# A change to a kernel

A Trainium2 kernel in Tile for eight cores. Each change is traced through the code before it is run; then its result is given, and at the end why.

## The inputs

From the reference program:

~~~python
D_MODEL = 1024
BATCH = 1
SEQ = 4096
DEPTH = 1
CHUNK = 64
Q_BLOCK = 128
FOX_HEADS = 8
FOX_HEAD_DIM = 64
FOX_WIDTH = FOX_HEADS * FOX_HEAD_DIM
RET_HEADS = 4
RET_HEAD_DIM = 128
RET_WIDTH = RET_HEADS * RET_HEAD_DIM
D_MIX = FOX_WIDTH + RET_WIDTH
SPLIT_SIZES = [FOX_WIDTH, FOX_WIDTH, FOX_WIDTH, FOX_WIDTH, FOX_HEADS, RET_WIDTH, RET_WIDTH, RET_WIDTH, RET_WIDTH]
D_IN = sum(SPLIT_SIZES)
ROPE_BASE = 10000.0
NORM_EPS = 1e-6
GN_EPS = 1e-5
kernel_name = "hybrid_fox_retention_block"
_drawn_inputs = setup_float32
def setup_float32(seed: int = 0) -> dict:
    key = jax.random.key(0)
    kx, kg1, kin, kfb, kout, kg2 = jax.random.split(key, 6)
    x = jax.random.normal(kx, (BATCH, SEQ, D_MODEL), jnp.float32)
    pre_norm_gain = 1.0 + 0.02 * jax.random.normal(kg1, (DEPTH, D_MODEL), jnp.float32)
    w_in = jax.random.normal(kin, (DEPTH, D_MODEL, D_IN), jnp.float32) * (D_MODEL ** -0.5)
    fox_forget_bias = jnp.linspace(1.0, 6.0, FOX_HEADS, dtype=jnp.float32)[None, :] + 0.01 * jax.random.normal(kfb, (DEPTH, FOX_HEADS), jnp.float32)
    w_out = jax.random.normal(kout, (DEPTH, D_MIX, D_MODEL), jnp.float32) * (D_MIX ** -0.5)
    post_norm_gain = 1.0 + 0.02 * jax.random.normal(kg2, (DEPTH, D_MODEL), jnp.float32)
    return {"x": x, "pre_norm_gain": pre_norm_gain, "w_in": w_in, "fox_forget_bias": fox_forget_bias, "w_out": w_out, "post_norm_gain": post_norm_gain}
def setup_float32(seed=0):
    import zlib
    import numpy as np
    out = dict(_drawn_inputs(seed))
    spreads = {}
    factors = {}
    for name, (base, spread) in spreads.items():
        noise = np.random.default_rng([zlib.crc32(name.encode()), seed]).standard_normal(out[name].shape)
        drawn = base * np.exp(spread * noise) if base else spread * noise
        out[name] = __import__('jax').numpy.asarray(drawn.astype(out[name].dtype))
    for name, factor in factors.items():
        out[name] = (out[name] * factor).astype(out[name].dtype)
    return out
def setup_inputs():
    return {k: jnp.asarray(v).astype(jnp.bfloat16) for k, v in setup_float32(0).items()}
~~~

## The kernel

This version passes the check below.

~~~python
import numpy as np
import ml_dtypes
import concourse.bass as bass
import concourse.tile as tile
from concourse import mybir
from concourse.libnrt import (
    PhysicalAddress,
    get_dma_mask_from_physical,
    logical_to_physical_core_id,
)
from concourse.kernels.custom_comms.mesh import (
    tile_mesh_allgather_device,
    tile_mesh_alltoall_device,
)
BF = mybir.dt.bfloat16
F32 = mybir.dt.float32
ACT = mybir.ActivationFunctionType
ALU = mybir.AluOpType
AX = mybir.AxisListType
GROUPS = [list(range(8))]
NP_BF = ml_dtypes.bfloat16
AXES = ("core_a", "core_b", "hbm")
VW = 68
def input_shard_spec():
    return {"x": (None, AXES, None)}
def _tables():
    lg = np.log1p(-np.exp(np.linspace(np.log(1.0 / 32), np.log(1.0 / 512), 4)))
    inv = 1.0 / (10000.0 ** (np.arange(64) / 64.0))
    ang = np.arange(4096)[:, None] * inv[None, :]
    cos, sin = np.cos(ang), np.sin(ang)
    rope = np.stack([cos, -sin, sin], 1).reshape(8, 4, 128, 3, 64).transpose(0, 2, 1, 3, 4)
    rope = np.ascontiguousarray(rope.reshape(8, 128, 768)).astype(NP_BF)
    i = np.arange(128)
    sc = 128.0 ** -0.5
    dec = np.zeros((128, 4, 4, 128))
    for h in range(4):
        for d in range(4):
            m = np.exp(lg[h] * np.abs(128 * d + i[None, :] - i[:, None]))
            if d == 0:
                m = m * ((i[:, None] // 64) <= (i[None, :] // 64))
            dec[:, h, d, :] = m * sc
    dec = dec.reshape(128, 2048).astype(NP_BF)
    loc = np.arange(512)
    qdec = np.exp(lg[:, None] * (loc[None, :] + 1.0))
    qdec = np.broadcast_to(qdec.reshape(1, 2048), (128, 2048)).astype(NP_BF)
    kdec = np.exp(lg[None, None, :] * (511.0 - (np.arange(4)[None, :, None] * 128 + i[:, None, None]))) * sc
    kdec = kdec.reshape(128, 16).astype(np.float32)
    wst = np.zeros((8, 8, 4))
    for r in range(8):
        for s in range(r):
            wst[r, s] = np.exp(lg * 512.0 * (r - 1 - s))
    wst = np.broadcast_to(wst.reshape(8, 1, 32), (8, 128, 32)).astype(np.float32)
    tri = (i[:, None] <= i[None, :]).astype(NP_BF)
    ident = np.eye(128).astype(NP_BF)
    neg = np.where(i[:, None] > i[None, :], -1e30, 0.0).astype(NP_BF)
    ones = np.ones((128, 128)).astype(NP_BF)
    blk = np.zeros((128, 2))
    blk[:64, 0] = 1
    blk[64:, 1] = 1
    cst = np.concatenate([tri, ident, neg, ones, blk.astype(NP_BF)], axis=1)
    return rope, dec, np.ascontiguousarray(qdec), kdec, np.ascontiguousarray(wst), cst
def kernel(tc, ins, outs):
    nc = tc.nc
    out = outs[0]
    rope_np, dec_np, qdec_np, kdec_np, wst_np, cst_np = _tables()
    rope_d = nc.inline_tensor(rope_np, name="ropetab")
    dec_d = nc.inline_tensor(dec_np, name="dectab")
    qdec_d = nc.inline_tensor(qdec_np, name="qdectab")
    kdec_d = nc.inline_tensor(kdec_np, name="kdectab")
    wst_d = nc.inline_tensor(wst_np, name="wsttab")
    cst_d = nc.inline_tensor(cst_np, name="csttab")
    x = ins["x"][0]
    w_in = ins["w_in"][0].rearrange("(k p) c -> p k c", p=128)
    w_out = ins["w_out"][0].rearrange("(k p) c -> p k c", p=128)
    pid = nc.sync.partition_id()
    from contextlib import ExitStack
    with ExitStack() as es:
        cp = es.enter_context(tc.sbuf_pool(name="const", bufs=1))
        wk = es.enter_context(tc.sbuf_pool(name="work", bufs=2))
        pp = es.enter_context(tc.sbuf_pool(name="pt", bufs=3))
        ps_s = es.enter_context(tc.psum_pool(name="ps_s", bufs=2))
        ps_a = es.enter_context(tc.psum_pool(name="ps_a", bufs=1))
        ps_g = es.enter_context(tc.psum_pool(name="ps_g", bufs=2))
        def T(name, shape, dt=BF, tag="", bufs=None):
            return cp.tile(shape, dt, name=name, tag=tag or name, bufs=bufs)
        xin = T("xin", [128, 4, 1024])
        cst = T("cst", [128, 514])
        g1b = T("g1b", [128, 1024])
        nc.scalar.dma_start(out=cst[:, 0:256], in_=cst_d[:, 0:256])
        for t in range(4):
            nc.sync.dma_start(out=xin[:, t, :], in_=x[t * 128:(t + 1) * 128, :])
        nc.scalar.dma_start(out=g1b[:], in_=ins["pre_norm_gain"][0:1, :].broadcast_to([128, 1024]))
        nc.scalar.dma_start(out=cst[:, 256:514], in_=cst_d[:, 256:514])
        tri, ident, neg, ones = cst[:, 0:128], cst[:, 128:256], cst[:, 256:384], cst[:, 384:512]
        def wload(name, c0, n, eng):
            t = T(name, [128, 8, n], tag="w" if n == 512 else "", bufs=4 if n == 512 else None)
            for k in ((0, 4), (4, 8)) if name == "wfv" else ((0, 8),):
                eng.dma_start(out=t[:, k[0]:k[1]], in_=w_in[:, k[0]:k[1], c0:c0 + n])
            return t
        wfv = wload("wfv", 1024, 512, nc.sync)
        wff = wload("wff", 2048, 8, nc.gpsimd)
        fbb = T("fbb", [128, 8])
        nc.gpsimd.dma_start(out=fbb[:], in_=ins["fox_forget_bias"][0:1, :].broadcast_to([128, 8]))
        wfk = wload("wfk", 512, 512, nc.sync)
        wfq = wload("wfq", 0, 512, nc.sync)
        wrk = wload("wrk", 2568, 512, nc.sync)
        rope = T("rope", [128, 4, 3, 64])
        nc.sync.dma_start(out=rope[:], in_=rope_d[bass.ds(pid, 1)].rearrange("o p (t c d) -> p (o t) c d", t=4, c=3))
        kdec = T("kdec", [128, 4, 4], F32)
        nc.sync.dma_start(out=kdec[:], in_=kdec_d[:, :].rearrange("p (t h) -> p t h", t=4))
        wst = T("wst", [128, 8, 4], F32)
        nc.sync.dma_start(out=wst[:], in_=wst_d[bass.ds(pid, 1)].rearrange("o p (r h) -> p (o r) h", r=8))
        wrv = wload("wrv", 3080, 512, nc.sync)
        wrq = wload("wrq", 2056, 512, nc.sync)
        dec = T("dec", [128, 4, 512])
        nc.sync.dma_start(out=dec[:], in_=dec_d[:, :].rearrange("p (h c) -> p h c", h=4))
        qdec = T("qdec", [128, 4, 512])
        nc.sync.dma_start(out=qdec[:], in_=qdec_d[:, :].rearrange("p (h c) -> p h c", h=4))
        wfz = wload("wfz", 1536, 512, nc.sync)
        wrz = wload("wrz", 3592, 512, nc.sync)
        wo = T("wo", [128, 8, 1024])
        nc.sync.dma_start(out=wo[:], in_=w_out)
        g2b = T("g2b", [128, 1024])
        nc.sync.dma_start(out=g2b[:], in_=ins["post_norm_gain"][0:1, :].broadcast_to([128, 1024]))
        mhalf = T("mhalf", [128, 16], F32)
        nc.vector.memset(mhalf[:], -0.5)
        def rsqrt(o, i, n):
            nc.gpsimd.tensor_tensor(out=o, in0=i, in1=mhalf[:, 0:n], op=ALU.pow)
        I32 = mybir.dt.int32
        def rsqrt_dve(o, i, n):
            yi = wk.tile([128, 4], I32, name="rsq_i")[:, 0:n]
            ya = wk.tile([128, 4], F32, name="rsq_a")[:, 0:n]
            yb = wk.tile([128, 4], F32, name="rsq_b")[:, 0:n]
            nc.vector.tensor_scalar(yi, i.bitcast(I32), 1, None, op0=ALU.logical_shift_right)
            nc.vector.tensor_scalar(yi, yi, -1, 0x5F3759DF, op0=ALU.mult, op1=ALU.add)
            y = yi.bitcast(F32)
            for it in range(3):
                nc.vector.tensor_tensor(out=ya, in0=y, in1=y, op=ALU.mult)
                nc.vector.scalar_tensor_tensor(out=yb, in0=ya, scalar=-0.5, in1=i, op0=ALU.mult, op1=ALU.mult)
                dst = o if it == 2 else y
                nc.vector.scalar_tensor_tensor(out=dst, in0=yb, scalar=1.5, in1=y, op0=ALU.add, op1=ALU.mult)
        ENG = mybir.EngineType
        es.enter_context(tc.manual_schedule(engines={ENG.PE, ENG.Activation, ENG.DVE, ENG.Pool}))
        xT = T("xT", [128, 8, 512])
        KT = T("KT", [128, 8, 512])
        QT = T("QT", [128, 8, 512])
        nc.gpsimd.memset(QT[64:128].rearrange("p r c -> p (r c)").bitcast(F32), 0.0)
        v_send = T("v_send", [128, 8, 4, VW], tag="vsz")
        one32 = T("one32", [128, 32], F32)
        nc.vector.memset(one32[:], 1.0)
        pf = ps_a.tile([128, 4, 8], F32, name="acc0")
        nc.vector.memset(pf[:], 0.0)
        warm = T("warm", [128, 1], F32)
        nc.scalar.activation(warm[:], one32[:, 0:1], ACT.Square)
        ring = {"wide": True, "n": 0}
        def gtile(shape, dt=F32):
            ring["n"] += 1
            if ring["wide"] and ring["n"] % 2:
                return ps_s.tile(shape, dt, name="st")
            return ps_g.tile(shape, dt, name="g")
        def proj_mm(p, w, t, ks=range(8)):
            for k in ks:
                nc.tensor.matmul(p[:], lhsT=xT[:, k, t * 128:(t + 1) * 128], rhs=w[:, k, :], start=(k == 0), stop=(k == 7))
        def proj_nat(w, t):
            p = gtile([128, 512], F32)
            proj_mm(p, w, t)
            return p
        def norm_stat(t):
            ssq = wk.tile([128, 1], F32, name="ssq", bufs=4)
            if t != 1:
                sq = wk.tile([128, 1024], BF, name="sq", bufs=1)
                nc.scalar.activation(sq[:], xin[:, t, :], ACT.Square, accum_out=ssq[:])
            else:
                sqv = wk.tile([128, 1024], BF, name="y")
                nc.vector.scalar_tensor_tensor(out=sqv[:], in0=xin[:, t, :], scalar=1.0, in1=xin[:, t, :], op0=ALU.mult, op1=ALU.mult, accum_out=ssq[:])
            return ssq
        def norm_rstd(ssq):
            ms = wk.tile([128, 1], F32, name="ms", bufs=4)
            nc.vector.tensor_scalar(ms[:], ssq[:], 1.0 / 1024, 1e-6, op0=ALU.mult, op1=ALU.add)
            rstd = wk.tile([128, 1], F32, name="rstd", bufs=4)
            rsqrt(rstd[:], ms[:], 1)
            return rstd
        def norm_scale(t, rstd):
            xs = wk.tile([128, 1024], BF, name="xs")
            nc.vector.scalar_tensor_tensor(out=xs[:], in0=xin[:, t, :], scalar=rstd[:], in1=g1b[:], op0=ALU.mult, op1=ALU.mult)
            return xs
        def norm_tr(t, xs):
            pt = gtile([128, 8, 128], BF)
            for k in range(8):
                nc.tensor.transpose(pt[:, k, :], xs[:, k * 128:(k + 1) * 128], ident)
            nc.scalar.copy(out=xT[:, :, t * 128:(t + 1) * 128], in_=pt[:])
        def v_tile(t):
            for k in range(8):
                nc.tensor.matmul(pf[:, t, :], lhsT=xT[:, k, t * 128:(t + 1) * 128], rhs=wff[:, k, :], start=False, stop=(k == 7), skip_group_check=True)
            p = proj_nat(wfv, t)
            nc.vector.tensor_copy(out=v_send[:, :, t, 0:64], in_=p[:].rearrange("p (h d) -> p h d", h=8))
        sqs = [norm_stat(t) for t in (0, 1, 2, 3)]
        rstds = [norm_rstd(q) for q in sqs[:2]]
        xs0 = norm_scale(0, rstds[0])
        xs1 = norm_scale(1, rstds[1])
        rstds += [norm_rstd(q) for q in sqs[2:]]
        norm_tr(0, xs0)
        norm_tr(1, xs1)
        xs2 = norm_scale(2, rstds[2])
        v_tile(0)
        norm_tr(2, xs2)
        xs3 = norm_scale(3, rstds[3])
        norm_tr(3, xs3)
        nc.gpsimd.memset(v_send[:, :, :, 64:VW], 1.0)
        nc.gpsimd.memset(KT[64:128].rearrange("p r c -> p (r c)").bitcast(F32), 0.0)
        nc.gpsimd.memset(KT[64:66, :, :], 1.0)
        for t in range(1, 4):
            v_tile(t)
        fl = T("fl", [128, 4, 8], F32)
        nc.vector.tensor_tensor(out=fl[:], in0=pf[:], in1=fbb[:].unsqueeze(1).broadcast_to([128, 4, 8]), op=ALU.add)
        fa = T("fa", [128, 32], F32)
        flf = fl[:].rearrange("p t h -> p (t h)")
        nc.scalar.activation(fa[:], flf, ACT.Abs)
        fe = T("fe", [128, 32], F32)
        nc.scalar.activation(fe[:], fa[:], ACT.Exp, scale=-1.0)
        fln = T("fln", [128, 32], F32)
        nc.scalar.activation(fln[:], fe[:], ACT.Ln, bias=1.0)
        logf = T("logf", [128, 4, 8], F32)
        nc.vector.scalar_tensor_tensor(out=logf[:].rearrange("p t h -> p (t h)"), in0=flf, scalar=0.0, in1=fln[:], op0=ALU.min, op1=ALU.subtract)
        lf_th = logf[:].rearrange("p t h -> p h t")
        nc.vector.tensor_copy(out=v_send[:, :, :, 65], in_=lf_th)
        nc.vector.tensor_tensor(out=v_send[:, :, :, 66], in0=lf_th, in1=v_send[:, :, :, 65], op=ALU.subtract)
        Vr = T("Vr", [128, 32, VW])
        tile_mesh_alltoall_device(tc, Vr[:].rearrange("p (r t) c -> p r (t c)", r=8), v_send[:].rearrange("p r t c -> p r (t c)"), replica_groups=GROUPS)
        for which, w in ((1, wfk), (0, wfq)):
            qk_send = T(f"qk_send{which}", [64, 8, 512], tag="big", bufs=2)
            for m in range(4):
                p = gtile([128, 512], F32)
                for k in range(8):
                    nc.tensor.matmul(p[:], lhsT=w[:, k, m * 128:(m + 1) * 128], rhs=xT[:, k, :], start=(k == 0), stop=(k == 7))
                sc = 1.0 if which else 0.125
                nc.scalar.activation(qk_send[:, 2 * m, :], p[0:64, :], ACT.Copy, scale=sc)
                nc.vector.tensor_scalar(qk_send[:, 2 * m + 1, :], p[64:128, :], sc, None, op0=ALU.mult)
            tile_mesh_alltoall_device(tc, (KT if which else QT)[0:64], qk_send[:], replica_groups=GROUPS)
        qT = T("qT", [128, 4, 512])
        kT = T("kT", [128, 4, 512])
        kd = T("kd", [128, 4, 512], tag="kdz")
        rv = T("rv", [128, 4, 512])
        def rope_mul(which, t, p):
            pb = wk.tile([128, 4, 2, 64], BF, name="pb")
            nc.scalar.copy(out=pb[:].rearrange("p h c d -> p (h c d)"), in_=p[:])
            a = wk.tile([128, 4, 2, 64], BF, name="rota")
            bb = wk.tile([128, 4, 2, 64], BF, name="rotb")
            nc.vector.tensor_tensor(out=a[:].rearrange("p h c d -> p (h c) d"), in0=pb[:].rearrange("p h c d -> p (h c) d"), in1=rope[:, t, 0:1, :].broadcast_to([128, 8, 64]), op=ALU.mult)
            for c in range(2):
                nc.vector.tensor_tensor(out=bb[:, :, c, :], in0=pb[:, :, 1 - c, :], in1=rope[:, t, 1 + c:2 + c, :].broadcast_to([128, 4, 64]), op=ALU.mult)
            rot = wk.tile([128, 512], BF, name="rot")
            nc.vector.tensor_tensor(out=rot[:], in0=a[:].rearrange("p h c d -> p (h c d)"), in1=bb[:].rearrange("p h c d -> p (h c d)"), op=ALU.add)
            if which:
                for h in range(4):
                    nc.vector.tensor_scalar(kd[:, t, h * 128:(h + 1) * 128], rot[:, h * 128:(h + 1) * 128], kdec[:, t, h:h + 1], None, op0=ALU.mult)
            return rot
        def ret_tr(which, t, rot, eng):
            pt = gtile([128, 4, 128], BF)
            for h in range(4):
                nc.tensor.transpose(pt[:, h, :], rot[:, h * 128:(h + 1) * 128], ident)
            dst = (kT if which else qT)[:, :, t * 128:(t + 1) * 128]
            if eng == "act":
                nc.scalar.copy(out=dst, in_=pt[:])
            else:
                nc.vector.tensor_copy(out=dst, in_=pt[:])
        pn = ps_a.tile([128, 3, 32], F32, name="acc0")
        hl = T("hl", [128, 2, 32])
        rows = T("rows", [64, 128])
        negc = T("negc", [128, 32], F32)
        cg = T("cg", [128, 32], F32)
        def c_mm():
            pc = gtile([128, 2, 32], F32)
            nc.vector.memset(pc[:], 0.0)
            for a, m in ((0, tri), (1, ones)):
                for c in (65, 66):
                    nc.tensor.matmul(pc[:, a, :], lhsT=m, rhs=Vr[:, :, c], start=False, stop=(c == 66), skip_group_check=True)
            cc = T("cc", [128, 2, 32], F32)
            nc.vector.tensor_copy(out=cc[:], in_=pc[:])
            incl = T("incl", [128, 32], F32)
            nc.vector.tensor_tensor_scan(out=incl[:], data0=one32[:], data1=cc[:, 1, :], initial=0.0, op0=ALU.mult, op1=ALU.add)
            nc.vector.tensor_tensor(out=cg[:], in0=incl[:], in1=cc[:, 1, :], op=ALU.subtract)
            nc.vector.tensor_tensor(out=cg[:], in0=cg[:], in1=cc[:, 0, :], op=ALU.add)
            nc.vector.tensor_scalar(negc[:], cg[:], -1.0, None, op0=ALU.mult)
        def qk_prod(r):
            prod = wk.tile([64, 2, 512], BF, name="xs")
            nc.vector.tensor_tensor(out=prod[:], in0=QT[0:64, r:r + 2, :], in1=KT[0:64, r:r + 2, :], op=ALU.mult)
            return prod
        def qk_norm_mm(col, r, prod):
            for i in range(8):
                nc.tensor.matmul(pn[:, col, 4 * r + i:4 * r + i + 1], lhsT=prod[:, i // 4, (i % 4) * 128:(i % 4 + 1) * 128], rhs=ones[0:64, 0:1], start=False, stop=True, skip_group_check=True)
        def r_rows():
            rr = T("rr", [128, 32], F32)
            nc.vector.tensor_tensor(out=rr[:], in0=cg[:], in1=pn[:, 0, :], op=ALU.subtract)
            nc.vector.tensor_copy(out=hl[:, 0, :], in_=rr[:])
            nc.vector.tensor_tensor(out=hl[:, 1, :], in0=rr[:], in1=hl[:, 0, :], op=ALU.subtract)
        def r_put():
            pr = gtile([64, 128], BF)
            nc.tensor.transpose(pr[:], hl[:].rearrange("p a j -> p (a j)"), ident)
            nc.vector.tensor_copy(out=rows[:], in_=pr[:])
            for a in range(2):
                nc.sync.dma_start(
                    out=QT[64 + a:65 + a].rearrange("o r (t i) -> o (r t) i", t=4),
                    in_=rows[32 * a:32 * a + 32, :])
        e_all = T("e_all", [128, 8, 512], tag="w", bufs=4)
        prev = None
        for t in range(4):
            rot = rope_mul(1, t, proj_nat(wrk, t))
            if prev is not None:
                ret_tr(1, t - 1, prev, "dve")
            prev = rot
            p = proj_nat(wrv, t)
            nc.scalar.copy(out=rv[:, t, :], in_=p[:])
        pe = ps_a.tile([128, 4, 128], F32, name="acc1")
        nc.vector.memset(pe[:], 0.0)
        nc.vector.memset(pn[:], 0.0)
        def e_mm():
            for t in range(4):
                for h in range(4):
                    nc.tensor.matmul(pe[:, h, :], lhsT=kd[:, t, h * 128:(h + 1) * 128], rhs=rv[:, t, h * 128:(h + 1) * 128], start=False, stop=(t == 3), skip_group_check=True)
            e_send = T("e_send", [128, 512])
            nc.scalar.copy(out=e_send[:], in_=pe[:].rearrange("p h d -> p (h d)"))
            tile_mesh_allgather_device(tc, e_all[:], e_send[:], "R p f -> S p R f", replica_groups=GROUPS)
        p = proj_nat(wrq, 0)
        ret_tr(1, 3, prev, "act")
        e_mm()
        rot = rope_mul(0, 0, p)
        c_mm()
        p = proj_nat(wrq, 1)
        ret_tr(0, 0, rot, "act")
        pr0 = qk_prod(0)
        pr2 = qk_prod(2)
        qk_norm_mm(0, 0, pr0)
        qk_norm_mm(0, 2, pr2)
        pr4 = qk_prod(4)
        pr6 = qk_prod(6)
        rot = rope_mul(0, 1, p)
        p = proj_nat(wrq, 2)
        qk_norm_mm(0, 4, pr4)
        qk_norm_mm(0, 6, pr6)
        r_rows()
        ret_tr(0, 1, rot, "act")
        rot = rope_mul(0, 2, p)
        r_put()
        p = proj_nat(wrq, 3)
        ret_tr(0, 2, rot, "act")
        rot3 = rope_mul(0, 3, p)
        ring["wide"] = False
        o_recvs = [None] * 4
        def units(b):
            solo, pairs = [], []
            for j in range(32):
                rj, tj = divmod(j, 4)
                rm = rj if tj <= b else rj + 1
                if rm > 7:
                    continue
                (solo if rm < 4 else pairs).append((j, rm))
            us = [[(j, rm, 0)] for j, rm in solo]
            for i in range(0, len(pairs), 2):
                us.append([(j, rm, 4 * a) for a, (j, rm) in enumerate(pairs[i:i + 2])])
            return us
        def attention(b):
            acc0 = ps_a.tile([128, 4, 65], F32, name="acc0")
            acc1 = ps_a.tile([128, 4, 65], F32, name="acc1")
            nc.vector.memset(acc0[:], 0.0)
            nc.vector.memset(acc1[:], 0.0)
            accs = (acc0, acc1)
            pend = []
            def av(unit, P):
                for j, rm, off in unit:
                    sh = off if rm < 4 else off - 4
                    for r in range(rm, 8):
                        c0 = (r + sh) * 128
                        nc.tensor.matmul(accs[r // 4][:, r % 4, :], lhsT=P[:, c0:c0 + 128], rhs=Vr[:, j, 0:65], start=False, stop=(j == 4 * r + b), skip_group_check=True)
            def qk(unit):
                st = ps_s.tile([128, 1024], F32, name="st")
                P = pp.tile([128, 1024], BF, name="P")
                for j, rm, off in unit:
                    rj, tj = divmod(j, 4)
                    sh = off if rm < 4 else off - 4
                    lhs = KT[:, rj, tj * 128:(tj + 1) * 128]
                    for hf in range(2):
                        r0, r1 = max(rm, 4 * hf), 4 * hf + 4
                        if r0 >= r1:
                            continue
                        diag = tj == b and r0 <= rj < r1
                        nc.tensor.matmul(st[:, (r0 + sh) * 128:(r1 + sh) * 128], lhsT=lhs, rhs=QT[:, r0:r1, b * 128:(b + 1) * 128], start=True, stop=not diag, skip_group_check=True)
                        if diag:
                            nc.tensor.matmul(st[:, (rj + sh) * 128:(rj + sh + 1) * 128], lhsT=ident, rhs=neg, start=False, stop=True, skip_group_check=True)
                for j, rm, off in unit:
                    sh = off if rm < 4 else off - 4
                    c0, c1 = (rm + sh) * 128, (8 + sh) * 128
                    nc.scalar.activation(P[:, c0:c1], st[:, c0:c1], ACT.Exp, bias=negc[:, j:j + 1])
                return P
            for u in units(b):
                P = qk(u)
                pend.append((u, P))
                if len(pend) > 2:
                    av(*pend.pop(0))
                yield sum(8 - rm for _, rm, _ in u) * 102
            for i, a in enumerate(pend):
                if i < len(pend) - 1:
                    av(*a)
                    yield 300
                else:
                    av(*a)
            o_send = wk.tile([128, 8, 64], BF, name="o_send")
            for hf in range(2):
                rec = wk.tile([128, 4], F32, name="rec")
                nc.vector.reciprocal(rec[:], accs[hf][:, :, 64])
                nc.vector.tensor_tensor(out=o_send[:, 4 * hf:4 * hf + 4, :], in0=accs[hf][:, :, 0:64], in1=rec[:].unsqueeze(2).broadcast_to([128, 4, 64]), op=ALU.mult)
            o_recv = T(f"o_recv{b}", [128, 8, 64])
            tile_mesh_alltoall_device(tc, o_recv[:], o_send[:], replica_groups=GROUPS)
            o_recvs[b] = o_recv
        szr = T("szr", [128, 4, 512], tag="kdz")
        szf = T("szf", [128, 4, 512], tag="vsz")
        mixT = T("mixT", [128, 8, 512], tag="w", bufs=4)
        scd = T("scd", [128, 4, 1280], tag="p12")
        soff = (0, 512, 896, 1152)
        qg = T("qg", [128, 4, 512])
        ew = e_all
        def gate(w, g, t):
            p = gtile([128, 512], F32)
            proj_mm(p, w, t, range(0, 4))
            yield ("mid", 1050)
            proj_mm(p, w, t, range(4, 8))
            th = wk.tile([128, 512], BF, name="th")
            nc.scalar.activation(th[:], p[:], ACT.Tanh, scale=0.5)
            nc.vector.scalar_tensor_tensor(out=g[:, t, :], in0=th[:], scalar=1.0, in1=p[:], op0=ALU.add, op1=ALU.mult)
            yield 1050
        def to_mixT(src, e0, t):
            pt = gtile([128, 4, 128], BF)
            for h in range(4):
                nc.tensor.transpose(pt[:, h, :], src[:, h * 128:(h + 1) * 128], ident)
            nc.vector.tensor_copy(out=mixT[:, e0:e0 + 4, t * 128:(t + 1) * 128], in_=pt[:])
        def ret_out(t, res):
            p = gtile([128, 4, 128], F32)
            nc.vector.memset(p[:], 0.0)
            for h in range(4):
                for a in range(t + 1):
                    nc.tensor.matmul(p[:, h, :], lhsT=scd[:, h, soff[a] + (t - a) * 128:soff[a] + (t - a + 1) * 128], rhs=rv[:, a, h * 128:(h + 1) * 128], start=False, stop=False, skip_group_check=True)
                nc.tensor.matmul(p[:, h, :], lhsT=qg[:, h, t * 128:(t + 1) * 128], rhs=ew[:, 0, h * 128:(h + 1) * 128], start=False, stop=True, skip_group_check=True)
                if h == 1:
                    yield ("mid", (t + 2) * 130)
            oret = wk.tile([128, 4, 128], F32, name="oret")
            nc.vector.tensor_copy(out=oret[:], in_=p[:])
            st6 = wk.tile([128, 4, 6], F32, name="st6")
            mv = wk.tile([128, 4, 2], F32, name="mv")
            for h in range(4):
                nc.vector.bn_stats(st6[:, h, :], oret[:, h, :])
            for h in range(4):
                nc.vector.bn_aggr(mv[:, h, :], st6[:, h, :])
            ve = wk.tile([128, 4], F32, name="ve")
            nc.vector.tensor_scalar(ve[:], mv[:, :, 1], 1.0, 1e-5, op0=ALU.mult, op1=ALU.add)
            rs = wk.tile([128, 4], F32, name="rs")
            rsqrt_dve(rs[:], ve[:], 4)
            on = wk.tile([128, 512], BF, name="on")
            for h in range(4):
                nc.vector.tensor_scalar(on[:, h * 128:(h + 1) * 128], oret[:, h, :], mv[:, h, 0:1], rs[:, h:h + 1], op0=ALU.subtract, op1=ALU.mult)
            mr = wk.tile([128, 512], BF, name="mr")
            nc.vector.scalar_tensor_tensor(out=mr[:], in0=on[:], scalar=0.5, in1=szr[:, t, :], op0=ALU.mult, op1=ALU.mult)
            res.append(mr)
            yield (t + 2) * 130
        ov = out[0].rearrange("(r t p) d -> t p r d", r=8, t=4)
        def gather_y(t, y):
            y_all = T("y_all", [128, 7, 1024], tag="big", bufs=2)
            with tc.collective(replica_groups=GROUPS, shared_outs=[y_all[:]], sems=1, alternate_barrier_sems=True) as cc:
                (recv,) = cc.sems
                for arm in tc.SwitchCoreId([ENG.Pool, ENG.SP], n=128):
                    rank = arm.logical % 8
                    base = arm.logical - rank
                    phys = [logical_to_physical_core_id(base + r, arm.node_id_4) for r in range(8)]
                    if rank == 0:
                        nc.sync.dma_start(out=ov[t][:, 0], in_=y[:])
                        cc.wait_entry_barrier(synchronizes=[y_all[:]])
                        cc.wait_inc(recv, sum(bin(get_dma_mask_from_physical(s, phys[0])).count("1") for s in phys[1:]), acquire=[y_all[:]])
                        nc.sync.dma_start(out=ov[t][:, 1:8], in_=y_all[:])
                    else:
                        dst = PhysicalAddress.from_phys(phys[0], node_id=arm.node_id_4)
                        cc.remote_dma(y_all[:, rank - 1, :], y[:], remote_sem=recv, pid=dst.pnc, routing_id=dst.rid, dma_engine_mask=get_dma_mask_from_physical(phys[rank], phys[0]))
        def out_tile(t):
            mf = wk.tile([128, 512], BF, name="mr")
            nc.vector.scalar_tensor_tensor(out=mf[:], in0=o_recvs[t][:].rearrange("p h d -> p (h d)"), scalar=0.5, in1=szf[:, t, :], op0=ALU.mult, op1=ALU.mult)
            to_mixT(mf, 0, t)
            yield 260
            ph = []
            ss2 = wk.tile([128, 2], F32, name="ss2")
            for n in range(2):
                p = gtile([128, 512], F32)
                for e in (4, 5, 6, 7, 0, 1, 2, 3):
                    nc.tensor.matmul(p[:], lhsT=mixT[:, e, t * 128:(t + 1) * 128], rhs=wo[:, e, n * 512:(n + 1) * 512], start=(e == 4), stop=(e == 3))
                    if e == 7:
                        yield 1050
                sq = wk.tile([128, 512], BF, name="sq", bufs=1)
                nc.scalar.activation(sq[:], p[:], ACT.Square, accum_out=ss2[:, n:n + 1])
                ph.append(p)
                yield 1050
            ms = wk.tile([128, 1], F32, name="ms", bufs=4)
            nc.vector.tensor_tensor(out=ms[:], in0=ss2[:, 0:1], in1=ss2[:, 1:2], op=ALU.add)
            nc.vector.tensor_scalar(ms[:], ms[:], 1.0 / 1024, 1e-6, op0=ALU.mult, op1=ALU.add)
            rstd = wk.tile([128, 1], F32, name="rstd", bufs=4)
            rsqrt_dve(rstd[:], ms[:], 1)
            y = wk.tile([128, 1024], BF, name="y")
            for n in range(2):
                yt = wk.tile([128, 512], F32, name="yt", bufs=1)
                s = slice(n * 512, (n + 1) * 512)
                nc.vector.scalar_tensor_tensor(out=yt[:], in0=ph[n][:], scalar=rstd[:], in1=g2b[:, s], op0=ALU.mult, op1=ALU.mult)
                nc.vector.tensor_tensor(out=y[:, s], in0=yt[:], in1=xin[:, t, s], op=ALU.add)
            gather_y(t, y)
        def fillers():
            ret_tr(0, 3, rot3, "dve")
            yield 260
            for h in range(4):
                nc.vector.tensor_tensor(out=qg[:, h], in0=qT[:, h], in1=qdec[:, h], op=ALU.mult)
                for a in range(4):
                    n = (4 - a) * 128
                    p = gtile([128, 512], F32)
                    nc.tensor.matmul(p[:, 0:n], lhsT=kT[:, h, a * 128:(a + 1) * 128], rhs=qT[:, h, a * 128:512], start=True, stop=True)
                    nc.vector.tensor_tensor(out=scd[:, h, soff[a]:soff[a] + n], in0=p[:, 0:n], in1=dec[:, h, 0:n], op=ALU.mult)
                    yield n / 1.95
            for c in range(4):
                r2 = slice(2 * c, 2 * c + 2)
                nc.vector.tensor_tensor(out=ew[:, r2].rearrange("p r (h d) -> p (r h) d", h=4), in0=e_all[:, r2].rearrange("p r (h d) -> p (r h) d", h=4), in1=wst[:, r2].rearrange("p r h -> p (r h)").unsqueeze(2).broadcast_to([128, 8, 128]), op=ALU.mult)
                yield 0
            for n in (4, 2, 1):
                nc.vector.tensor_tensor(out=ew[:, 0:n, :], in0=ew[:, 0:n, :], in1=ew[:, n:2 * n, :], op=ALU.add)
                yield 0
            mr = []
            for t in range(4):
                yield from gate(wrz, szr, t)
                yield from ret_out(t, mr)
                yield from gate(wfz, szf, t)
                if t:
                    to_mixT(mr[t - 1], 4, t - 1)
                    state["ret"] = t - 1
                yield 260
            to_mixT(mr[3], 4, 3)
            state["ret"] = 3
            yield 260
        from collections import deque
        queue = deque([fillers()])
        todo = []
        state = {"budget": 0.0, "mid": False, "ret": -1}
        def pump():
            while state["budget"] > 0:
                if todo and not state["mid"] and state["ret"] >= todo[0]:
                    queue.appendleft(out_tile(todo.pop(0)))
                if not queue:
                    return
                d = next(queue[0], None)
                if d is None:
                    queue.popleft()
                    state["mid"] = False
                else:
                    state["mid"] = isinstance(d, tuple)
                    state["budget"] -= d[1] if state["mid"] else d
        RATIO = (0.55, 0.55, 0.55, 0.5)
        for b in range(4):
            for i, c in enumerate(attention(b)):
                if b > 0 and i == (16 if b < 3 else 20):
                    todo.append(b - 1)
                state["budget"] += c * RATIO[b]
                pump()
        ring["wide"] = True
        state["budget"] = 1e9
        pump()
        for _ in out_tile(3):
            pass
~~~

## The check

Each version is built for the chip and then run in the instruction-level simulator with its race detector on. The run must end, and the outputs must be finite and agree with the reference within bounds. A version can fail by a data race, a semaphore race, a deadlock, NaN or inf, wrong values, a read of memory that it has not written, or a refusal by the build. The simulator fills memory that was never written with NaN and refuses most reads of bytes that still belong to an earlier tile. Tile gives a tile its slot at its first write; tiles of one tag take their slots in the order in which the code first writes them, while other ready work may be reordered; a deadlock over slots is found when the kernel is built.

## Change 1, to the kernel above

~~~diff
--- before.py
+++ after.py
@@ -5,6 +5,7 @@
 from concourse import mybir
 from concourse.libnrt import (
     PhysicalAddress,
+    crosses_d2d,
     get_dma_mask_from_physical,
     logical_to_physical_core_id,
 )
@@ -149,7 +150,6 @@
         one32 = T("one32", [128, 32], F32)
         nc.vector.memset(one32[:], 1.0)
         pf = ps_a.tile([128, 4, 8], F32, name="acc0")
-        nc.vector.memset(pf[:], 0.0)
         warm = T("warm", [128, 1], F32)
         nc.scalar.activation(warm[:], one32[:, 0:1], ACT.Square)
         ring = {"wide": True, "n": 0}
@@ -191,7 +191,7 @@
             nc.scalar.copy(out=xT[:, :, t * 128:(t + 1) * 128], in_=pt[:])
         def v_tile(t):
             for k in range(8):
-                nc.tensor.matmul(pf[:, t, :], lhsT=xT[:, k, t * 128:(t + 1) * 128], rhs=wff[:, k, :], start=False, stop=(k == 7), skip_group_check=True)
+                nc.tensor.matmul(pf[:, t, :], lhsT=xT[:, k, t * 128:(t + 1) * 128], rhs=wff[:, k, :], start=(k == 0), stop=(k == 7), skip_group_check=True)
             p = proj_nat(wfv, t)
             nc.vector.tensor_copy(out=v_send[:, :, t, 0:64], in_=p[:].rearrange("p (h d) -> p h d", h=8))
         sqs = [norm_stat(t) for t in (0, 1, 2, 3)]
@@ -242,7 +242,7 @@
         kd = T("kd", [128, 4, 512], tag="kdz")
         rv = T("rv", [128, 4, 512])
         def rope_mul(which, t, p):
-            pb = wk.tile([128, 4, 2, 64], BF, name="pb")
+            pb = wk.tile([128, 4, 2, 64], BF, name="pb", tag="th")
             nc.scalar.copy(out=pb[:].rearrange("p h c d -> p (h c d)"), in_=p[:])
             a = wk.tile([128, 4, 2, 64], BF, name="rota")
             bb = wk.tile([128, 4, 2, 64], BF, name="rotb")
@@ -271,10 +271,9 @@
         cg = T("cg", [128, 32], F32)
         def c_mm():
             pc = gtile([128, 2, 32], F32)
-            nc.vector.memset(pc[:], 0.0)
             for a, m in ((0, tri), (1, ones)):
                 for c in (65, 66):
-                    nc.tensor.matmul(pc[:, a, :], lhsT=m, rhs=Vr[:, :, c], start=False, stop=(c == 66), skip_group_check=True)
+                    nc.tensor.matmul(pc[:, a, :], lhsT=m, rhs=Vr[:, :, c], start=(c == 65), stop=(c == 66), skip_group_check=True)
             cc = T("cc", [128, 2, 32], F32)
             nc.vector.tensor_copy(out=cc[:], in_=pc[:])
             incl = T("incl", [128, 32], F32)
@@ -288,7 +287,7 @@
             return prod
         def qk_norm_mm(col, r, prod):
             for i in range(8):
-                nc.tensor.matmul(pn[:, col, 4 * r + i:4 * r + i + 1], lhsT=prod[:, i // 4, (i % 4) * 128:(i % 4 + 1) * 128], rhs=ones[0:64, 0:1], start=False, stop=True, skip_group_check=True)
+                nc.tensor.matmul(pn[:, col, 4 * r + i:4 * r + i + 1], lhsT=prod[:, i // 4, (i % 4) * 128:(i % 4 + 1) * 128], rhs=ones[0:64, 0:1], start=True, stop=True, skip_group_check=True)
         def r_rows():
             rr = T("rr", [128, 32], F32)
             nc.vector.tensor_tensor(out=rr[:], in0=cg[:], in1=pn[:, 0, :], op=ALU.subtract)
@@ -312,12 +311,10 @@
             p = proj_nat(wrv, t)
             nc.scalar.copy(out=rv[:, t, :], in_=p[:])
         pe = ps_a.tile([128, 4, 128], F32, name="acc1")
-        nc.vector.memset(pe[:], 0.0)
-        nc.vector.memset(pn[:], 0.0)
         def e_mm():
-            for t in range(4):
-                for h in range(4):
-                    nc.tensor.matmul(pe[:, h, :], lhsT=kd[:, t, h * 128:(h + 1) * 128], rhs=rv[:, t, h * 128:(h + 1) * 128], start=False, stop=(t == 3), skip_group_check=True)
+            for h in range(4):
+                for t in range(4):
+                    nc.tensor.matmul(pe[:, h, :], lhsT=kd[:, t, h * 128:(h + 1) * 128], rhs=rv[:, t, h * 128:(h + 1) * 128], start=(t == 0), stop=(t == 3), skip_group_check=True)
             e_send = T("e_send", [128, 512])
             nc.scalar.copy(out=e_send[:], in_=pe[:].rearrange("p h d -> p (h d)"))
             tile_mesh_allgather_device(tc, e_all[:], e_send[:], "R p f -> S p R f", replica_groups=GROUPS)
@@ -348,36 +345,39 @@
         ring["wide"] = False
         o_recvs = [None] * 4
         def units(b):
-            solo, pairs = [], []
+            us, room = [], [0, 0]
             for j in range(32):
                 rj, tj = divmod(j, 4)
                 rm = rj if tj <= b else rj + 1
                 if rm > 7:
                     continue
-                (solo if rm < 4 else pairs).append((j, rm))
-            us = [[(j, rm, 0)] for j, rm in solo]
-            for i in range(0, len(pairs), 2):
-                us.append([(j, rm, 4 * a) for a, (j, rm) in enumerate(pairs[i:i + 2])])
+                if rm < 4:
+                    us.append([(j, rm, 0)])
+                    continue
+                n = 8 - rm
+                bank = next((k for k in range(2) if room[k] >= n), None)
+                if bank is None:
+                    us.append([])
+                    room, bank = [4, 4], 0
+                c0 = 4 * bank + 4 - room[bank]
+                us[-1].append((j, rm, c0 - rm))
+                room[bank] -= n
             return us
         def attention(b):
             acc0 = ps_a.tile([128, 4, 65], F32, name="acc0")
             acc1 = ps_a.tile([128, 4, 65], F32, name="acc1")
-            nc.vector.memset(acc0[:], 0.0)
-            nc.vector.memset(acc1[:], 0.0)
             accs = (acc0, acc1)
             pend = []
             def av(unit, P):
-                for j, rm, off in unit:
-                    sh = off if rm < 4 else off - 4
+                for j, rm, sh in unit:
                     for r in range(rm, 8):
                         c0 = (r + sh) * 128
-                        nc.tensor.matmul(accs[r // 4][:, r % 4, :], lhsT=P[:, c0:c0 + 128], rhs=Vr[:, j, 0:65], start=False, stop=(j == 4 * r + b), skip_group_check=True)
+                        nc.tensor.matmul(accs[r // 4][:, r % 4, :], lhsT=P[:, c0:c0 + 128], rhs=Vr[:, j, 0:65], start=(j == 0 and r % 4 == 0), stop=(j == 4 * r + b), skip_group_check=True)
             def qk(unit):
                 st = ps_s.tile([128, 1024], F32, name="st")
                 P = pp.tile([128, 1024], BF, name="P")
-                for j, rm, off in unit:
+                for j, rm, sh in unit:
                     rj, tj = divmod(j, 4)
-                    sh = off if rm < 4 else off - 4
                     lhs = KT[:, rj, tj * 128:(tj + 1) * 128]
                     for hf in range(2):
                         r0, r1 = max(rm, 4 * hf), 4 * hf + 4
@@ -387,8 +387,7 @@
                         nc.tensor.matmul(st[:, (r0 + sh) * 128:(r1 + sh) * 128], lhsT=lhs, rhs=QT[:, r0:r1, b * 128:(b + 1) * 128], start=True, stop=not diag, skip_group_check=True)
                         if diag:
                             nc.tensor.matmul(st[:, (rj + sh) * 128:(rj + sh + 1) * 128], lhsT=ident, rhs=neg, start=False, stop=True, skip_group_check=True)
-                for j, rm, off in unit:
-                    sh = off if rm < 4 else off - 4
+                for j, rm, sh in unit:
                     c0, c1 = (rm + sh) * 128, (8 + sh) * 128
                     nc.scalar.activation(P[:, c0:c1], st[:, c0:c1], ACT.Exp, bias=negc[:, j:j + 1])
                 return P
@@ -397,13 +396,11 @@
                 pend.append((u, P))
                 if len(pend) > 2:
                     av(*pend.pop(0))
-                yield sum(8 - rm for _, rm, _ in u) * 102
+                n = sum(8 - rm for _, rm, _ in u)
+                yield n * 102, n * 107 + 60 * len(u)
             for i, a in enumerate(pend):
-                if i < len(pend) - 1:
-                    av(*a)
-                    yield 300
-                else:
-                    av(*a)
+                yield 600, 1000
+                av(*a)
             o_send = wk.tile([128, 8, 64], BF, name="o_send")
             for hf in range(2):
                 rec = wk.tile([128, 4], F32, name="rec")
@@ -421,13 +418,14 @@
         ew = e_all
         def gate(w, g, t):
             p = gtile([128, 512], F32)
-            proj_mm(p, w, t, range(0, 4))
-            yield ("mid", 1050)
-            proj_mm(p, w, t, range(4, 8))
-            th = wk.tile([128, 512], BF, name="th")
+            for k in (0, 2, 4):
+                proj_mm(p, w, t, range(k, k + 2))
+                yield ("mid", 525)
+            proj_mm(p, w, t, range(6, 8))
+            th = wk.tile([128, 512], BF, name="th", tag="th")
             nc.scalar.activation(th[:], p[:], ACT.Tanh, scale=0.5)
             nc.vector.scalar_tensor_tensor(out=g[:, t, :], in0=th[:], scalar=1.0, in1=p[:], op0=ALU.add, op1=ALU.mult)
-            yield 1050
+            yield 525
         def to_mixT(src, e0, t):
             pt = gtile([128, 4, 128], BF)
             for h in range(4):
@@ -435,13 +433,12 @@
             nc.vector.tensor_copy(out=mixT[:, e0:e0 + 4, t * 128:(t + 1) * 128], in_=pt[:])
         def ret_out(t, res):
             p = gtile([128, 4, 128], F32)
-            nc.vector.memset(p[:], 0.0)
             for h in range(4):
                 for a in range(t + 1):
-                    nc.tensor.matmul(p[:, h, :], lhsT=scd[:, h, soff[a] + (t - a) * 128:soff[a] + (t - a + 1) * 128], rhs=rv[:, a, h * 128:(h + 1) * 128], start=False, stop=False, skip_group_check=True)
+                    nc.tensor.matmul(p[:, h, :], lhsT=scd[:, h, soff[a] + (t - a) * 128:soff[a] + (t - a + 1) * 128], rhs=rv[:, a, h * 128:(h + 1) * 128], start=(a == 0), stop=False, skip_group_check=True)
                 nc.tensor.matmul(p[:, h, :], lhsT=qg[:, h, t * 128:(t + 1) * 128], rhs=ew[:, 0, h * 128:(h + 1) * 128], start=False, stop=True, skip_group_check=True)
-                if h == 1:
-                    yield ("mid", (t + 2) * 130)
+                if h < 3:
+                    yield ("mid", (t + 2) * 66)
             oret = wk.tile([128, 4, 128], F32, name="oret")
             nc.vector.tensor_copy(out=oret[:], in_=p[:])
             st6 = wk.tile([128, 4, 6], F32, name="st6")
@@ -460,53 +457,80 @@
             mr = wk.tile([128, 512], BF, name="mr")
             nc.vector.scalar_tensor_tensor(out=mr[:], in0=on[:], scalar=0.5, in1=szr[:, t, :], op0=ALU.mult, op1=ALU.mult)
             res.append(mr)
-            yield (t + 2) * 130
+            yield (t + 2) * 66
         ov = out[0].rearrange("(r t p) d -> t p r d", r=8, t=4)
-        def gather_y(t, y):
-            y_all = T("y_all", [128, 7, 1024], tag="big", bufs=2)
-            with tc.collective(replica_groups=GROUPS, shared_outs=[y_all[:]], sems=1, alternate_barrier_sems=True) as cc:
-                (recv,) = cc.sems
+        def gather_y(t, y, s):
+            w = s.stop - s.start
+            y_all = T("y_all", [128, 7, w], tag="big", bufs=2)
+            with tc.collective(replica_groups=GROUPS, shared_outs=[y_all[:]], sems=2, alternate_barrier_sems=True) as cc:
                 for arm in tc.SwitchCoreId([ENG.Pool, ENG.SP], n=128):
                     rank = arm.logical % 8
                     base = arm.logical - rank
                     phys = [logical_to_physical_core_id(base + r, arm.node_id_4) for r in range(8)]
+                    adr = [PhysicalAddress.from_phys(p, node_id=arm.node_id_4) for p in phys]
+                    mask = [get_dma_mask_from_physical(p, phys[0]) for p in phys]
+                    far = [int(crosses_d2d(a.pnc, adr[0].pnc)) for a in adr]
                     if rank == 0:
-                        nc.sync.dma_start(out=ov[t][:, 0], in_=y[:])
+                        nc.sync.dma_start(out=ov[t][:, 0, s], in_=y[:, s])
                         cc.wait_entry_barrier(synchronizes=[y_all[:]])
-                        cc.wait_inc(recv, sum(bin(get_dma_mask_from_physical(s, phys[0])).count("1") for s in phys[1:]), acquire=[y_all[:]])
-                        nc.sync.dma_start(out=ov[t][:, 1:8], in_=y_all[:])
+                        for grp in range(2):
+                            cores = [r for r in range(1, 8) if far[r] == grp]
+                            if not cores:
+                                continue
+                            runs = []
+                            for r in cores:
+                                if runs and runs[-1][1] == r:
+                                    runs[-1][1] = r + 1
+                                else:
+                                    runs.append([r, r + 1])
+                            cc.wait_inc(cc.sems[grp], sum(bin(mask[r]).count("1") for r in cores), acquire=[y_all[:, a - 1:e - 1] for a, e in runs])
+                            for a, e in runs:
+                                nc.sync.dma_start(out=ov[t][:, a:e, s], in_=y_all[:, a - 1:e - 1])
                     else:
-                        dst = PhysicalAddress.from_phys(phys[0], node_id=arm.node_id_4)
-                        cc.remote_dma(y_all[:, rank - 1, :], y[:], remote_sem=recv, pid=dst.pnc, routing_id=dst.rid, dma_engine_mask=get_dma_mask_from_physical(phys[rank], phys[0]))
+                        cc.remote_dma(y_all[:, rank - 1, :], y[:, s], remote_sem=cc.sems[far[rank]], pid=adr[0].pnc, routing_id=adr[0].rid, dma_engine_mask=mask[rank])
         def out_tile(t):
-            mf = wk.tile([128, 512], BF, name="mr")
+            last = t == 3
+            mf = wk.tile([128, 512], BF, name="mf", bufs=1)
+            p0 = [gtile([128, 512], F32) for _ in range(2)] if last else None
+            def half(p, n, es):
+                for e in es:
+                    nc.tensor.matmul(p[:], lhsT=mixT[:, e, t * 128:(t + 1) * 128], rhs=wo[:, e, n * 512:(n + 1) * 512], start=(e == 4), stop=(e == 3))
+            if last:
+                for n in range(2):
+                    half(p0[n], n, (4, 5, 6, 7))
             nc.vector.scalar_tensor_tensor(out=mf[:], in0=o_recvs[t][:].rearrange("p h d -> p (h d)"), scalar=0.5, in1=szf[:, t, :], op0=ALU.mult, op1=ALU.mult)
             to_mixT(mf, 0, t)
             yield 260
             ph = []
             ss2 = wk.tile([128, 2], F32, name="ss2")
             for n in range(2):
-                p = gtile([128, 512], F32)
-                for e in (4, 5, 6, 7, 0, 1, 2, 3):
-                    nc.tensor.matmul(p[:], lhsT=mixT[:, e, t * 128:(t + 1) * 128], rhs=wo[:, e, n * 512:(n + 1) * 512], start=(e == 4), stop=(e == 3))
-                    if e == 7:
-                        yield 1050
+                if last:
+                    p = p0[n]
+                else:
+                    p = gtile([128, 512], F32)
+                    for es in ((4, 5), (6, 7), (0, 1)):
+                        half(p, n, es)
+                        yield ("mid", 525)
+                half(p, n, (0, 1, 2, 3) if last else (2, 3))
                 sq = wk.tile([128, 512], BF, name="sq", bufs=1)
                 nc.scalar.activation(sq[:], p[:], ACT.Square, accum_out=ss2[:, n:n + 1])
                 ph.append(p)
-                yield 1050
+                yield ("mid", 525)
             ms = wk.tile([128, 1], F32, name="ms", bufs=4)
             nc.vector.tensor_tensor(out=ms[:], in0=ss2[:, 0:1], in1=ss2[:, 1:2], op=ALU.add)
             nc.vector.tensor_scalar(ms[:], ms[:], 1.0 / 1024, 1e-6, op0=ALU.mult, op1=ALU.add)
             rstd = wk.tile([128, 1], F32, name="rstd", bufs=4)
-            rsqrt_dve(rstd[:], ms[:], 1)
+            (rsqrt if last else rsqrt_dve)(rstd[:], ms[:], 1)
             y = wk.tile([128, 1024], BF, name="y")
             for n in range(2):
                 yt = wk.tile([128, 512], F32, name="yt", bufs=1)
                 s = slice(n * 512, (n + 1) * 512)
                 nc.vector.scalar_tensor_tensor(out=yt[:], in0=ph[n][:], scalar=rstd[:], in1=g2b[:, s], op0=ALU.mult, op1=ALU.mult)
                 nc.vector.tensor_tensor(out=y[:, s], in0=yt[:], in1=xin[:, t, s], op=ALU.add)
-            gather_y(t, y)
+                if last:
+                    gather_y(t, y, s)
+            if not last:
+                gather_y(t, y, slice(0, 1024))
         def fillers():
             ret_tr(0, 3, rot3, "dve")
             yield 260
@@ -539,7 +563,7 @@
             yield 260
         from collections import deque
         queue = deque([fillers()])
-        todo = []
+        todo, queued = [], set()
         state = {"budget": 0.0, "mid": False, "ret": -1}
         def pump():
             while state["budget"] > 0:
@@ -554,12 +578,18 @@
                 else:
                     state["mid"] = isinstance(d, tuple)
                     state["budget"] -= d[1] if state["mid"] else d
-        RATIO = (0.55, 0.55, 0.55, 0.5)
+        RATIO = 0.55
+        state["budget"] = 3500.0
+        pump()
         for b in range(4):
-            for i, c in enumerate(attention(b)):
-                if b > 0 and i == (16 if b < 3 else 20):
+            since = 0.0
+            for pe_ns, act_ns in attention(b):
+                fill = max(RATIO * pe_ns, act_ns - pe_ns)
+                since += pe_ns + fill
+                if b > 0 and since > 13000 and b - 1 not in queued:
+                    queued.add(b - 1)
                     todo.append(b - 1)
-                state["budget"] += c * RATIO[b]
+                state["budget"] += fill
                 pump()
         ring["wide"] = True
         state["budget"] = 1e9
~~~

### Trace

1. The diff, hunk by hunk.
- Import of `crosses_d2d`.
- `pf` (tag `acc0`): memset removed, `start=(k == 0)`.
- `pb` moves to work tag `th`.
- `pc`: memset removed, `start=(c == 65)`. `qk_norm_mm`: `start=True`.
- `pe`, `pn`: memsets removed; `e_mm` loops h outside t with `start=(t == 0)`.
- `units`: packs blocks by bank into `st`/`P`; `av` and `qk` take `sh`; `acc0`/`acc1` memsets removed, with a start at j=0, r%4==0.
- `attention` yields pairs.
- `gate` and `ret_out`: finer yields; the `ret_out` memset is gone.
- `gather_y`: column slice, two semaphores, runs of cores.
- `out_tile`: `mf` gets its own tag, `p0` comes early for t=3, gpsimd `rsqrt`, two half gathers.
- Driver: initial budget 3500, `since` trigger.

2. `pf` is [128,4,8] F32, 128 bytes of one bank. At t=0, k=0 the start clears the bank's bits and writes columns 0..7; k=1..7 add. At t=1 the start clears the bits again, but group 0 is already finished. Does clearing lose t=0's sums? The Trainium skill's PSUM page says that only bits are cleared and data stays readable. All 32 columns are written before `fl` reads them. No loss.

3. `pc`: a=0 runs c=65 (start) then c=66 (add); a=1 repeats in columns 32..63. `cc` reads exactly those 64. `pn`: calls with r=0,2,4,6 write columns 0..7, 8..15, 16..23, 24..31 of col 0, each a whole product. Cols 1 and 2 are never written now; are they read? `r_rows` reads only `pn[:, 0, :]`. That closes it.

4. `pe`: under the old t-outer order a start per h would have cleared the other heads' bits. The new loop is h outer: t=0 starts, t=1..3 add, then the next h. One group is open at a time. `kd` and `rv` for all t are written before `e_mm()`.

5. `acc0`, b=0. The first unit is j=0, `rm`=0. `av` runs r=0 with start (bank bits cleared, columns 0..64 written), then r=1..3 without start: bits clear, so overwrite. r=4 starts `acc1` likewise. For j=1, tj=1 > 0, so `rm`=1, and r=1..7 add. Does any block precede j=0? `us` is filled in j order and `pend` is FIFO, so none does. For later b, `tj=0 <= b` still gives `rm`=0. The next b's first write to the slot must follow the DVE reads of the old accumulators; Tile tracks that release. All 260 columns are written, since every r receives j=0.

6. Packing, b=0. Solos: j=0..12 with `rm`<4. j=13,14,15 have `rm`=4, n=4: j=13 finds `room=[0,0]`, so a new unit with bank 0, c0=0, sh=-4. j=14 takes bank 1, c0=4, sh=0. j=15 opens a new unit, bank 0; j=16 (rj=4, tj=0, rm=4) takes bank 1. j=17 (rm=5, n=3): new unit, c0=0, sh=-5, room [1,4]; j=18 n=3: bank 1, c0=4, sh=-1. j=19 n=3: neither 1 nor 1 suffices, new unit. Last: j=28, rm=7, n=1, fits a single column block. j=29..31 have rm=8 and are skipped. Does a later solo get mixed into a partly filled unit? After the first `rm`=4 every later j has rm≥4, so no.

7. `qk` for j=17: hf=0 gives r0=5, r1=4, skipped; hf=1 writes (5-5)*128..(8-5)*128, 0..384, inside bank 0. A second block in that bank uses `start=True` at its own columns; the diag add follows at once after its own block's matmul, so its bits are still set. Exp reads c0..c1 per block, all written; `av` reads `P` at (r+sh)*128, the same columns. Consistent.

8. `stop=(j == 4 * r + b)`: the last j for row r is rj=r, tj=b. Correct, and order is ascending.

9. `pb` and `th` are both 1024 bytes, two slots. All `pb` writes precede the first gate, and their readers lie within `rope_mul`. `mf` adds 1 KiB while tag `pb` loses 2 KiB: no growth.

10. Fillers. `state["budget"] = 3500`: 260 plus 4 × 656 is about 2885, leaving 615. The zero-cost `ew` steps all run, then gate yields leave 90 and then -435. So DVE waits for the allgather before attention starts. Could that cycle? The allgather was issued in `e_mm` and depends on nothing in attention. `gate` holds one `g` slot at "mid"; attention uses only `st` and the accumulators.

11. `ret_out`: per h, a=0 starts, others and the `qg` matmul add, then the next h starts in other columns. PE work between yields goes to other banks.

12. Held `g` slots. `out_tile` for t<3 holds two `g` tiles until `y`; all its yields after the first are ("mid", 525), so `pump` inserts nothing on top. At the 260 yield nothing is held. For t=3, `ring["wide"]` is true: `p0` takes one `st` and one `g`, and `to_mixT` takes a third tile; two slots of each tag exist. No slot cycle.

13. Is `out_tile(b-1)` always queued? For b=1 the blocks number 112+16=128, 13056 ns of `pe_ns`, with fill above 20000 in all; `since > 13000` is met, and more so for b=2,3. The final `pump` drains `todo`, with `ret`=3 set by the fillers.

14. `half` for t<3: e=4 starts, e=3 stops across (4,5),(6,7),(0,1),(2,3). For t=3: (4..7), then (0..3) after `to_mixT` writes rows 0..3. `mixT` rows 4..7 for t=3 come from `to_mixT(mr[3], 4, 3)`, drained before. `rsqrt` on gpsimd has SBUF operands only, as in `norm_rstd`.

15. `gather_y`. `ov[t][:, a:e, s]` is [128, e-a, w], matching `y_all[:, a-1:e-1]`. A sender uses `cc.sems[far[rank]]` and `mask[rank]`; rank 0 sums bits of the same `mask[r]` over the same group. Can one group's increments meet the other's wait? Each has its own semaphore, so each wait needs all of its group. Runs cover r=1..7 exactly once. Rank 0 waits both nonempty groups before the stores.

16. Slots of `big`: after the two `qk_send` tiles, y_all goes t0, t1, t2, t3a, t3b alternately. t3b reuses t2's slot; the entry barrier guards it. The second half of `y` is written while the first is sent: disjoint columns. Signatures of `crosses_d2d` and of the collective's internals are not printed, including `mask[0]` from a core to itself.

17. Weighing: no printed line yields a fault. The riskiest new access is the memset-free accumulator, closed by `start=(j == 0 and r % 4 == 0)` with j=0 first in every bank. The split receive semaphores come second, closed by the shared `far` and `mask` lists. The forecast is a pass.

Verdict before the run: it passes the check (chance of passing: 81 in 100).

### Result

The version passed the check.

## Why change 1 passed

A near version deadlocked:

~~~text
concourse.bass_interp.DeadlockException: Deadlock detected!
Tile mr_1485 (needed by I-1486, InstTensorScalarPtr from kernel.py::501) is waiting for a slot of tag 'mr' (without tag= or offset=, a tile's tag is its name) of pool 'work' (bufs=2); all of that tag's slots are held by mr_1209, mr_1483.
If the tiles on a line above must be live at the same time, raise bufs= for their tag or give some of them another tag.
Core 0, ins I-1488, InstMatmult from kernel.py::432 deadlocked waiting for instruction I-1486, InstTensorScalarPtr from kernel.py::501 to complete in instruction I-1488
[cut]
~~~

From that version to this one:

~~~diff
--- before.py
+++ after.py
@@ -243,5 +243,5 @@
         rv = T("rv", [128, 4, 512])
         def rope_mul(which, t, p):
-            pb = wk.tile([128, 4, 2, 64], BF, name="pb")
+            pb = wk.tile([128, 4, 2, 64], BF, name="pb", tag="th")
             nc.scalar.copy(out=pb[:].rearrange("p h c d -> p (h c d)"), in_=p[:])
             a = wk.tile([128, 4, 2, 64], BF, name="rota")
@@ -423,5 +423,5 @@
                 yield ("mid", 525)
             proj_mm(p, w, t, range(6, 8))
-            th = wk.tile([128, 512], BF, name="th")
+            th = wk.tile([128, 512], BF, name="th", tag="th")
             nc.scalar.activation(th[:], p[:], ACT.Tanh, scale=0.5)
             nc.vector.scalar_tensor_tensor(out=g[:, t, :], in0=th[:], scalar=1.0, in1=p[:], op0=ALU.add, op1=ALU.mult)
@@ -491,5 +491,5 @@
         def out_tile(t):
             last = t == 3
-            mf = wk.tile([128, 512], BF, name="mr")
+            mf = wk.tile([128, 512], BF, name="mf", bufs=1)
             p0 = [gtile([128, 512], F32) for _ in range(2)] if last else None
             def half(p, n, es):
~~~

The place that could most easily have broken is the `work` slot that `out_tile` needs for `mf`. `ret_out(t)` writes `mr[t]`, while `mr[t-1]` stays live until `to_mixT(mr[t - 1], 4, t - 1)`, which follows `gate(wfz, szf, t)`. From `ret_out`'s last yield to that call, both slots of tag `mr` (bufs=2) are full. `ret_out`'s last yield is a plain number, so `mid` is False and `pump` may insert `out_tile` exactly there.

In the near version `mf` was `name="mr"`, a third tile of the tag. Its message fits: `mr_1485` waits while `mr_1209` and `mr_1483` hold both slots. Its line 501, counted on from the hunk header at 491, is the write of `mf`. The message gives the holders no roles, but the only other tiles of the tag are those of `ret_out`, which makes them `mr[t-1]` and `mr[t]`. I-1488, a matmul, waits for I-1486: line 432, counted on from the hunk header at 423, is the transpose in `to_mixT`, here of `mf`, issued on PE ahead of the transposes that would free `mr_1209`.

`name="mf", bufs=1` removes the third claimant, and one slot is enough because `to_mixT(mf, 0, t)` follows its write directly. The rule, that tiles of one tag share `bufs` slots, is stated by the message.

The earlier kernel also had `name="mr"` for `mf`; there the fixed triggers (`i == 16`, or 20) and coarser yields likely placed `out_tile` elsewhere. That placement is not traced here.

On a chip. No chip run of this version is shown, and a pass in the simulator leaves that open.

The trace in hindsight. Step 9 met the deciding line but weighed only bytes: "`mf` adds 1 KiB while tag `pb` loses 2 KiB". Its sum is right, yet the sharing of `mr` slots was never asked about; step 12 checked the insertion points for PSUM tiles only.

Step 15 is false in "Rank 0 waits both nonempty groups before the stores": `wait_inc` as called here holds no engine, and each store waits only for the count of the group that acquired its slice of `y_all`, so the first group's stores need not wait for the second.

The PSUM steps recount correctly, and the simulator pass agrees with them. Step 16 left `crosses_d2d` and the collective's internals open; the pass settles them for the simulator only.

To carry over. When a change moves where a generator's work is inserted, list the tiles of each tag live at every yield that permits insertion, and compare that count plus the inserted tile with `bufs`.
